# A change to a kernel

A Trainium2 kernel in Tile for eight cores. Each change is traced through the code before it is run; then its result is given, and at the end why.

## The inputs

From the reference program:

~~~python
D_MODEL = 1024
BATCH = 1
SEQ = 512
DEPTH = 2
MIX_WIDTH = D_MODEL
CONV_WIDTH = MIX_WIDTH // 2
CONV_GROUPS = 8
CONV_K = 3
RET_HEADS = 4
RET_WIDTH = MIX_WIDTH - CONV_WIDTH
RET_HEAD_DIM = RET_WIDTH // RET_HEADS
CHUNK = 128
D_FF = 4 * D_MODEL
ROPE_BASE = 10000.0
EPS = 1e-6
N_MOD = 6
IN_SIZES = (CONV_WIDTH, CONV_WIDTH, CONV_WIDTH, RET_WIDTH, RET_WIDTH, RET_WIDTH, RET_WIDTH)
IN_COLS = sum(IN_SIZES)
IN_SPLITS = [int(s) for s in np.cumsum(IN_SIZES)[:-1]]
kernel_name = "hybrid_shortconv_retention_adaln_trunk"
_drawn_inputs = setup_float32
def setup_float32(seed: int = 0) -> dict:
    key = jax.random.key(0)
    ks = jax.random.split(key, 14)
    f32 = jnp.float32
    x = jax.random.normal(ks[0], (BATCH, SEQ, D_MODEL), f32)
    c = jax.random.normal(ks[1], (BATCH, D_MODEL), f32)
    norm1_g = 1.0 + 0.05 * jax.random.normal(ks[2], (DEPTH, D_MODEL), f32)
    w_in = jax.random.normal(ks[3], (DEPTH, D_MODEL, IN_COLS), f32) * D_MODEL ** -0.5
    conv_w = jax.random.normal(ks[4], (DEPTH, CONV_K, CONV_WIDTH), f32) * CONV_K ** -0.5
    ret_norm_g = 1.0 + 0.05 * jax.random.normal(ks[5], (DEPTH, RET_WIDTH), f32)
    w_out = jax.random.normal(ks[6], (DEPTH, MIX_WIDTH, D_MODEL), f32) * MIX_WIDTH ** -0.5
    norm2_g = 1.0 + 0.05 * jax.random.normal(ks[7], (DEPTH, D_MODEL), f32)
    w_up = jax.random.normal(ks[8], (DEPTH, D_MODEL, D_FF), f32) * D_MODEL ** -0.5
    w_down = jax.random.normal(ks[9], (DEPTH, D_FF, D_MODEL), f32) * D_FF ** -0.5
    w_ada = jax.random.normal(ks[10], (DEPTH, D_MODEL, N_MOD * D_MODEL), f32) * (0.5 * D_MODEL ** -0.5)
    b_ada = 0.02 * jax.random.normal(ks[11], (DEPTH, N_MOD * D_MODEL), f32)
    final_g = 1.0 + 0.05 * jax.random.normal(ks[12], (D_MODEL,), f32)
    return {"x": x, "c": c, "norm1_g": norm1_g, "w_in": w_in, "conv_w": conv_w,
            "ret_norm_g": ret_norm_g, "w_out": w_out, "norm2_g": norm2_g,
            "w_up": w_up, "w_down": w_down, "w_ada": w_ada, "b_ada": b_ada,
            "final_g": final_g}
def setup_float32(seed=0):
    import zlib
    import numpy as np
    out = dict(_drawn_inputs(seed))
    spreads = {}
    factors = {'ret_norm_g': 5.365}
    for name, (base, spread) in spreads.items():
        noise = np.random.default_rng([zlib.crc32(name.encode()), seed]).standard_normal(out[name].shape)
        drawn = base * np.exp(spread * noise) if base else spread * noise
        out[name] = __import__('jax').numpy.asarray(drawn.astype(out[name].dtype))
    for name, factor in factors.items():
        out[name] = (out[name] * factor).astype(out[name].dtype)
    return out
def setup_inputs():
    return {k: jnp.asarray(v).astype(jnp.bfloat16) for k, v in setup_float32(0).items()}
~~~

## The kernel

This version passes the check below. Parts that the changes do not touch are left out, as marked.

~~~python
import math
import numpy as np
import concourse.bass as bass
from concourse import mybir
BF = mybir.dt.bfloat16
F32 = mybir.dt.float32
ALU = mybir.AluOpType
ACT = mybir.ActivationFunctionType
P = 128
MM = 0.068
D = 1024
T = 512
NC = 4
EPS = 1e-6
BUFS = {"hs": 4, "y": 4, "r": 3, "sq": 4, "row": 4, "rms": 3, "ln": 3, "rc": 4, "gt": 4, "qk": 4, "G1": 4, "cv": 3, "G2": 4, "ge": 4, "xb": 4, "t1": 3, "t2": 3, "vr": 3, "vm": 4, "sT": 3, "osq": 3, "otmp": 3, "orstd": 3}
NBUFS = {"in": 2, "pr": 1, "ff": 3, "misc": 2}
# ... lines 17 to 25 stand in the diff
    }
def _tables():
    import ml_dtypes
    d = 128
    inv = 10000.0 ** (-np.arange(0, d, 2, dtype=np.float64) / d)
# ... lines 31 to 38 stand in the diff
    dec = np.zeros((4, P, 4, P))
# ... lines 40 to 50 stand in the diff
        self.idx, self.eng, self.dur, self.fn, self.deps, self.prio, self.alloc = idx, eng, dur, fn, deps, prio, alloc
        self.start = self.end = None
        self.at = prio
        self.link = None
class Plan:
    SAME = {"PE": 0.0, "DVE": 0.12, "ACT": 0.15, "POOL": 0.05, "SP": 0.0, "DMA": 0.0, "CLOCK": 0.0}
    def __init__(self):
        self.tasks = []
        self.slots = {}
    def slot(self, tag):
        rec = {"tag": tag, "readers": []}
        return rec
    def add(self, eng, dur, fn, deps, prio, alloc=None, reads=()):
        norm = []
        for d in deps:
# ... lines 66 to 68 left out
            if lat is None:
                lat = self.SAME[eng] if t.eng == eng else (0.22 if t.eng == "ACT" else 0.14)
            norm.append((t, lat))
        t = Task(len(self.tasks), eng, dur, fn, norm, prio, alloc)
        for rec in reads:
            rec["readers"].append(t)
        self.tasks.append(t)
        return t
    def order(self, nbufs):
# ... lines 78 to 94 left out
        def ready(t):
# ... lines 96 to 100 left out
            if t.link is not None and len(sent) >= 4:
                done = sent[-4].link.end
# ... lines 103 to 114 left out
        while left:
# ... lines 116 to 137 left out
            if t.link is not None:
                sent.append(t)
            if t.alloc is not None:
                users[t.alloc["tag"]].append(t.alloc)
            todo[e].remove(t)
            if not todo[e]:
                del todo[e]
            left -= 1
        return sorted(self.tasks, key=lambda t: (t.start, t.idx))
def kernel(tc, ins, outs):
# ... lines 148 to 157 stand in the diff
    with es:
        res = es.enter_context(tc.sbuf_pool(name="res", bufs=1))
        wk = es.enter_context(tc.sbuf_pool(name="wk", bufs=3))
        pp = es.enter_context(tc.psum_pool(name="pp", bufs=8))
        def R(shape, dt, name, tag=None):
            return res.tile(shape, dt, name=name, tag=tag or name)
        def W(shape, dt, tag):
            return wk.tile(shape, dt, name=tag, tag=tag, bufs=BUFS.get(tag, 2))
        def PS(tag, name):
            return pp.tile([P, 512], F32, name=name, tag=tag, bufs=NBUFS[tag])
        def PSB(tag, name):
            return pp.tile([P, 1024], BF, name=name, tag=tag, bufs=NBUFS[tag])
# ... lines 170 to 178 stand in the diff
        nc.vector.memset(onesm[:], 1.0 / 128.0)
        epst = R([P, 1], F32, "epst")
        nc.vector.memset(epst[:], EPS)
        stat = R([P, 16 * P], BF, "stat")
        nc.vector.memset(stat[:], 0.0)
        zrow = R([P, 1280], BF, "zrow")
        nc.gpsimd.memset(zrow[:], 0.0)
        bpad = R([P, 4, P], BF, "bpad")
        nc.vector.memset(bpad[:], 0.0)
# ... lines 188 to 202 stand in the diff
        wout = [R([P, 8, P], BF, f"wout{l}") for l in range(2)]
        wup = [R([P, 8, 512], BF, "wup0"), None]
        wdn = [R([P, 4, D], BF, "wdn0"), None]
        wa2 = R([P, 8, 768], BF, "wa2", tag="wa2")
        mb = R([P, 8, 4], F32, "mb")
        mc = R([P, 8, 6], F32, "mc")
        yall = [[R([P, 8, P], BF, f"yall{l}_{c}") for c in range(NC)] for l in range(2)]
        h2all = [[R([P, 8, P], BF, f"h2all{l}_{c}") for c in range(NC)] for l in range(2)]
        rs = [[R([P, 8, P], BF, f"rs{l}_{c}") for c in range(NC)] for l in range(2)]
        h1 = [[R([P, 8, P], BF, f"h1_{l}_{c}") for c in range(NC)] for l in range(2)]
        fin = [R([P, 8, P], BF, f"fin{c}") for c in range(NC)]
        ssall = [R([P, 8, 1], F32, f"ssall{c}") for c in range(NC)]
# ... lines 215 to 217 left out
        xres = R([P, NC, P], F32, "xres")
        VT = R([P, 16], F32, "VT")
        own = {}
        st = {}
        plan = Plan()
        free_sems = []
        own_cols = bass.ds(pid * 128, P)
        loads = []
        pace = [0.0, 0.0]
# ... lines 227 to 236 stand in the diff
                    tc.add_manual_dep(inst.ins, prev[0].ins.name, gate_info, reason="bounds the loads in flight")
                    return inst
            box = [None]
            insts.append(box)
            if pace[1]:
                pace[0] += pace[1]
                gate = plan.add("CLOCK", 0.0, None, [], pace[0])
                deps = (*deps, gate)
                plain = fn
                def fn():
                    inst = plain()
                    if last_pe[0] is not None:
                        tc.add_manual_dep(inst.ins, last_pe[0].ins.name, gate_info, reason="paces the weight loads")
                    return inst
            final = fn
            def fn():
                box[0] = final()
            q = plan.add("SP", 0.46, fn, deps, 0)
            t = plan.add("DMA", dur, None, [(q, 0.7)], 0)
            loads.append(t)
            return (t, 1.0)
# ... lines 258 to 300 stand in the diff
        def load_wup(l):
            for k in range(8):
                L["wup", l] = load(0.4, dma(lambda k=k: wup[l][:, k, :], ins["w_up"][l][k * P:(k + 1) * P, :]))
        def load_wdn(l, deps=()):
            for k in range(4):
# ... lines 306 to 313 stand in the diff
        def bcast(dst, src, pat, dur, deps, prio, kind="repeat"):
            def fn():
                sem = free_sems.pop(0)
                d = dst()
                inc = own["cc"].remote_dma_broadcast_einops(d, src(), remote_sem=sem, **{kind: pat})
                own["cc"].wait_inc(sem, inc, acquire=[d])
            b = plan.add("POOL", 0.08, fn, deps, prio)
            t = plan.add("DMA", dur, None, [(b, 0.33)], prio)
# ... lines 322 to 324 left out
        PE, DVE, ACTE = "PE", "DVE", "ACT"
        add = plan.add
        act = nc.scalar.activation
        vec = nc.vector
        def mm(o, lhsT, rhs, start, stop):
            last_pe[0] = nc.tensor.matmul(o, lhsT, rhs, start=start, stop=stop)
        sidx = [0]
        def stats(key, src, dep, prio, tag="misc"):
# ... lines 333 to 335 left out
            def f_sq():
                d["sq"] = W([P, P], BF, "sq")
                act(d["sq"][:], src(), ACT.Square)
            t1 = add(ACTE, 0.2, f_sq, dep, prio)
            rec = plan.slot(tag)
            def f_mm():
                d["ps"] = PS(tag, "pst")
                mm(d["ps"][:, 0:P], ones[:], d["sq"][:], True, True)
            t2 = add(PE, MM, f_mm, [t1], prio, alloc=rec)
# ... lines 345 to 351 left out
        def ln_ms(key, prio, tag="misc"):
# ... lines 353 to 358 left out
            t1 = add(PE, MM, f_mm, [r], prio, alloc=rec)
# ... lines 360 to 362 left out
            t2 = add(ACTE, 0.25, f_ln, [t1], prio, reads=[rec])
# ... lines 364 to 369 left out
        def rcol(key, prio, tag="misc"):
# ... lines 371 to 376 left out
            t1 = add(PE, 0.05, f_mm, [r], prio, alloc=rec)
            def f_a():
                d["rc"] = W([P, 1], F32, "rc")
                act(d["rc"][:], d["ps"][:, 0:1], ACT.Ln, bias=epst[:, 0:1], scale=1.0 / D)
                act(d["rc"][:], d["rc"][:], ACT.Exp, scale=-0.5)
            t2 = add(ACTE, 0.5, f_a, [t1], prio, reads=[rec])
            return d, t2
        d0 = {}
        rx = plan.slot("misc")
        def f():
            d0["px"] = PSB("misc", "px")
            for c in range(NC):
                nc.tensor.transpose(d0["px"][:, c * P:(c + 1) * P], xo[:, c, :], ident)
        t_px = add(PE, 0.45, f, [L["xo"], L["const0"]], 0, alloc=rx)
        rc_ = plan.slot("misc")
        def f():
            d0["pc"] = PSB("misc", "pc")
            nc.tensor.transpose(d0["pc"][:, 0:8], crow[:], ident[0:8, 0:8])
        t_pc = add(PE, 0.12, f, [L["crow"], L["const0"]], 0, alloc=rc_)
        ce = R([P, 8], F32, "ce")
        cact = R([P, 8], BF, "cact")
        def f():
            act(ce[:], d0["pc"][:, 0:8], ACT.Exp, scale=-1.0)
            act(ce[:], ce[:], ACT.Ln, bias=1.0)
            act(ce[:], ce[:], ACT.Exp, scale=-1.0)
        t_ce = add(ACTE, 0.6, f, [t_pc], 0, reads=[rc_])
        t_cact = add(DVE, 0.1, lambda: vec.tensor_tensor(out=cact[:], in0=d0["pc"][:, 0:8], in1=ce[:], op=ALU.mult), [t_ce], 0, reads=[rc_])
        sq0 = R([P, 512], BF, "sq0")
        row0 = R([1, 512], BF, "row0")
        ln0 = R([P, 512], F32, "ln0")
# ... lines 407 to 415 stand in the diff
            dd = {}
            rec = plan.slot("ff")
            def f(sl=sl, dd=dd):
                dd["ps"] = PS("ff", "ps0")
                mm(dd["ps"][:, sl], ones[:], sq0[:, sl], True, True)
            t = add(PE, n_ / 1200.0, f, [t_sq[g], t_r0.get("p")], q, alloc=rec)
            t_r0["p"] = t
            t = add(ACTE, 0.06 + n_ / 1200.0, lambda sl=sl, dd=dd: act(row0[:, sl], dd["ps"][0:1, sl], ACT.Copy), [t, t_r0.get("r")], q, reads=[rec])
            t_r0["r"] = t
            got = bcast(lambda sl=sl: stat[0:8, sl], lambda sl=sl: row0[:, sl], "R p f -> S (R p) f", 0.02, [t], q)
            rec2 = plan.slot("ff")
            def f(sl=sl, dd=dd):
                dd["ps1"] = PS("ff", "ps1")
                mm(dd["ps1"][:, sl], ones[:], stat[:, sl], True, True)
            t = add(PE, n_ / 1200.0, f, [got], q, alloc=rec2)
            t_ps1 = t
            t = add(ACTE, 0.1 + n_ / 1000.0, lambda sl=sl, dd=dd: act(ln0[:, sl], dd["ps1"][:, sl], ACT.Ln, bias=epst[:, 0:1], scale=1.0 / D), [t, t_r0.get(0)], q, reads=[rec2])
            t_r0[g] = add(ACTE, 0.1 + n_ / 1000.0, lambda sl=sl: act(ln0[:, sl], ln0[:, sl], ACT.Exp, scale=-0.5), [t], q)
        sidx[0] = 4
        rw = plan.slot("in")
        def f():
            warm = PS("in", "warm")
            for k in range(7):
                mm(warm[:], stat[:, 512:640], stat[:, 512:1024], True, True)
        add(PE, 3.0, f, [t_ps1], 50, alloc=rw)
        ra = plan.slot("misc")
        def f():
            d0["pa"] = PS("misc", "pa")
            for m in (1, 0):
                for k in range(8):
                    mm(d0["pa"][:, m:m + 1], was[m][:, k, :], cact[:, k:k + 1], k == 0, k == 7)
# ... lines 447 to 473 stand in the diff
            def f(c=c, d=d):
                rr = ln0[:, c * P:(c + 1) * P]
                vec.scalar_tensor_tensor(out=rr, in0=xres[:, c, :], scalar=a1[:], in1=rr, op0=ALU.mult, op1=ALU.mult)
                d["hs"] = W([P, P], BF, "hs")
                vec.tensor_scalar(out=d["hs"][:], in0=rr, scalar1=vs[:, 2:3], scalar2=None, op0=ALU.add)
            t = add(DVE, 0.55, f, [t_r0[min(c, 1)], t_a1, t_xres], c + 2)
            rcv["h1", 0, c] = bcast(lambda c=c: h1[0][c][:], lambda d=d: d["hs"][:], AG, 0.73, [t], c + 2)
        def gemv(dst, wt, nt, boff, name, wdep, prio):
            d = {}
            rec = plan.slot("misc")
            prev = t_cact
            for m in range(nt):
                def f(m=m):
                    if m == 0:
                        d["ps"] = PS("misc", "ps_" + name)
                    ps = d["ps"]
                    for k in range(8):
                        mm(ps[:, m:m + 1], wt[:, k, m * P:(m + 1) * P], cact[:, k:k + 1], k == 0, False)
                    mm(ps[:, m:m + 1], zrow[:, boff + m * P:boff + (m + 1) * P], ones[:, 0:1], False, True)
                prev = add(PE, 0.3, f, [prev, wdep], prio, alloc=rec if m == 0 else None)
            def f():
                d["src"] = R([P, nt], F32, "src_" + name)
                vec.tensor_copy(d["src"][:], d["ps"][:, 0:nt])
            t = add(DVE, 0.07, f, [prev], prio, reads=[rec])
            return bcast(dst, lambda: d["src"][:], AG, 0.06, [t], prio), prev
        def bias_cols(tiles, sh, name, deps, prio):
# ... lines 500 to 502 left out
            t = add(DVE, 0.07, lambda: vec.tensor_copy(shb[:], sh()), deps, prio)
# ... lines 504 to 519 left out
            def f():
                d["pt"] = PSB("misc", "pbt")
                for m in range(4):
                    nc.tensor.transpose(d["pt"][:, m * P:(m + 1) * P], bpad[:, m, :], ident)
# ... lines 524 to 528 left out
            def f():
                vec.tensor_copy(o[:].rearrange("p (m o) -> p m o", o=1), full[:].rearrange("p r m -> p (r m)").rearrange("p (m j) -> p m j", j=8)[:, :, bass.ds(pid_v, 1)])
# ... lines 531 to 552 left out
                def f(q=q):
                    if q == 0:
                        alloc_win1(m)
                    return nc.sync.dma_start(out=win[1][m][:, 2 * q:2 * q + 2, :], in_=w_in[1][2 * q * P:(2 * q + 2) * P, bass.ds(offs[m], P)].rearrange("(k p) c -> p k c", p=P))
# ... lines 557 to 561 left out
            def f(k=k):
                if k == 0:
                    wup[1] = R([P, 8, 768], BF, "wup1", tag="wa2")[:, :, 0:512]
                return nc.sync.dma_start(out=wup[1][:, k, :], in_=ins["w_up"][1][k * P:(k + 1) * P, :])
# ... lines 566 to 568 left out
                def f(k=k, hh=hh):
                    if k == 0 and hh == 0:
                        alloc_wdn1()
                    return nc.sync.dma_start(out=wdn[1][:, k, 512 * hh:512 * hh + 512], in_=ins["w_down"][1][k * P:(k + 1) * P, 512 * hh:512 * hh + 512])
# ... lines 573 to 576 left out
        def f():
            vec.scalar_tensor_tensor(out=ac[:, 0:1], in0=oc[:, 1:2], scalar=1.0, in1=VT[:, 1:2], op0=ALU.add, op1=ALU.mult)
            vec.scalar_tensor_tensor(out=ac[:, 1:2], in0=oc[:, 4:5], scalar=1.0, in1=VT[:, 3:4], op0=ALU.add, op1=ALU.mult)
# ... lines 580 to 587 left out
        def f():
            vec.tensor_scalar(out=dg[:, 0, :], in0=ident, scalar1=own["g2", 1], scalar2=None, op0=ALU.mult)
            vec.tensor_scalar(out=dg[:, 1, :], in0=ident, scalar1=VT[:, 4:5], scalar2=None, op0=ALU.mult)
        t = add(DVE, 0.3, f, [t_mc, t_vt], P_C + 20)
        rr_ = plan.slot("misc")
        def f():
            d0["prow"] = PS("misc", "prow")
            mm(d0["prow"][:, 0:256], ones[:], dg[:].rearrange("p a b -> p (a b)"), True, True)
        t = add(PE, 0.14, f, [t], P_C + 20, alloc=rr_)
        own["rowt"] = add(ACTE, 0.27, lambda: act(rowt[:].rearrange("p a b -> p (a b)"), d0["prow"][:, 0:256], ACT.Copy), [t], P_C + 20, reads=[rr_])
        kr = [[None] * NC for _ in range(2)]
        vv = [[None] * NC for _ in range(2)]
        done = {}
        def IN(l, c):
# ... lines 602 to 617 left out
            def f():
                d["pvg"] = PS("in", "pvg")
                for k in range(8):
                    mm(d["pvg"][:, 128:256], win[l][3][:, k, :], h[:, k, :], k == 0, lo and k == 7)
            t = add(PE, 8 * MM, f, [got, L["win", l, 3]], p + 0.1, alloc=rg)
            def f():
                for k in range(8):
                    mm(d["pvg"][:, 0:128], h[:, k, :], win[l][2][:, k, :], k == 0 and lo, lo and k == 7)
            tv = add(PE, 8 * MM, f, [got, t, L["win", l, 2]], p + 0.2)
            if lo:
                def f():
                    d["qk"] = W([P, 2, P], BF, "qk")
                    act(d["qk"][:].rearrange("p a b -> p (a b)"), d["pqk"][:, 0:256], ACT.Copy)
                d["t_qk"] = add(ACTE, 0.27, f, [tq], p + 0.3, reads=[rq])
                def f():
                    d["g"] = W([P, P], BF, "gt")
                    act(d["g"][:], d["pvg"][:, 128:256], ACT.Copy)
                d["t_g"] = add(ACTE, 0.16, f, [t], p + 0.5, reads=[rg])
            else:
# ... lines 637 to 642 left out
                def f():
                    for m in range(2):
                        mm(d["pqk"][:, m * P:(m + 1) * P], br[:, m, :], dl["rms"][:], False, m == 1)
                tq = add(PE, 2 * MM, f, [tq, t_rms, t_br], p + 0.15)
                def f():
                    mm(d["pvg"][:, 128:256], br[:, 3, :], dl["rms"][:], False, False)
                    mm(d["pvg"][:, 0:128], dl["rms"][:], br[:, 2, :], False, True)
                tv = add(PE, 2 * MM, f, [tv, t_rms, t_br], p + 0.25)
                def f():
                    d["qk"] = W([P, 2, P], BF, "qk")
                    vec.tensor_tensor(out=d["qk"][:], in0=d["pqk"][:, 0:256].rearrange("p (a b) -> p a b", a=2), in1=dl["r"][:].unsqueeze(1).to_broadcast([P, 2, P]), op=ALU.mult)
                d["t_qk"] = add(DVE, 0.34, f, [tq, t_r], p + 0.3, reads=[rq])
                def f():
                    d["g"] = W([P, P], BF, "gt")
                    vec.tensor_tensor(out=d["g"][:], in0=d["pvg"][:, 128:256], in1=dl["r"][:], op=ALU.mult)
                d["t_g"] = add(DVE, 0.2, f, [tv, t_r], p + 0.5, reads=[rg])
            def f():
                d["vr"] = W([P, P], BF, "vr")
                d["vm"] = W([P, 1], F32, "vm")
                sc = 1.0 if lo else dc["rc"][:, 0:1]
                act(d["vr"][:], d["pvg"][:, 0:128], ACT.Copy, scale=sc, accum_out=d["vm"][:])
# ... lines 664 to 671 stand in the diff
            rp = plan.slot("pr")
            def f():
# ... lines 674 to 691 stand in the diff
            def f():
                d["psc"] = PS("misc", "psc")
                for j in range(c + 1):
                    mm(d["psc"][:, j * P:(j + 1) * P], kr[l][j][:, 1, :], kr[l][c][:, 0, :], True, True)
# ... lines 696 to 702 stand in the diff
                for j in range(c + 1):
                    mm(d["pr"][:, 256:384], vv[l][j][:], d["sT"][:, j * P:(j + 1) * P], j == 0, j == c)
            t_o = add(PE, (c + 1) * MM, f, [t] + [done["v", l, j] for j in range(c + 1)], p + 0.5, alloc=rp)
            def f():
                d["osq"] = W([P, P], BF, "osq")
                act(d["osq"][:], d["pr"][:, 256:384], ACT.Square)
            t = add(ACTE, 0.16, f, [t_o], p + 0.5, reads=[rp])
            t_var = add(PE, MM, lambda: mm(d["pr"][:, 384:512], onesm[:], d["osq"][:], True, True), [t], p + 0.6)
            def f():
                d["rstd"] = W([P, P], F32, "rstd")
                act(d["rstd"][:], d["pr"][:, 384:512], ACT.Ln, bias=epst[:, 0:1])
            t = add(ACTE, 0.25, f, [t_var], p + 0.6, reads=[rp])
            t_rstd = add(ACTE, 0.2, lambda: act(d["rstd"][:], d["rstd"][:], ACT.Exp, scale=-0.5), [t], p + 0.6)
            def f():
                d["e"] = W([P, P], F32, "ge")
                act(d["e"][:], d["g"][:], ACT.Exp, scale=-1.0)
            t = add(ACTE, 0.2, f, [d["t_g"]], p + 0.4)
            t = add(ACTE, 0.2, lambda: act(d["e"][:], d["e"][:], ACT.Ln, bias=1.0), [t], p + 0.4)
            t = add(ACTE, 0.2, lambda: act(d["e"][:], d["e"][:], ACT.Exp, scale=-1.0), [t], p + 0.4)
            def f():
                d["G1"] = W([P, P], BF, "G1")
                vec.scalar_tensor_tensor(out=d["G1"][:], in0=d["g"][:], scalar=VT[:, 5 + l:6 + l], in1=d["e"][:], op0=ALU.mult, op1=ALU.mult)
# ... lines 725 to 738 stand in the diff
            t_g2 = add(DVE, 0.135, f, [t, d["t_g"]], p + 0.45)
            def f():
                d["tmp"] = W([P, P], F32, "otmp")
                vec.tensor_tensor(out=d["tmp"][:], in0=d["pr"][:, 256:384], in1=d["G1"][:], op=ALU.mult)
            t = add(DVE, 0.2, f, [t_o, t_g1], p + 0.6, reads=[rp])
            t = add(DVE, 0.2, lambda: vec.tensor_tensor(out=d["tmp"][:], in0=d["tmp"][:], in1=d["rstd"][:], op=ALU.mult), [t, t_rstd], p + 0.6)
            def f():
                d["y"] = W([P, P], BF, "y")
                vec.tensor_tensor(out=d["y"][:], in0=d["tmp"][:], in1=d["G2"][:], op=ALU.add)
            t = add(DVE, 0.2, f, [t, t_g2], p + 0.6)
            rcv["y", l, c] = bcast(lambda: yall[l][c][:], lambda: d["y"][:], AG, 0.73, [t], p + 0.6)
        def send_x(l, c, key, scale, dst, t, deps, p):
            d = {}
            def f():
                d["hs"] = W([P, P], BF, "hs")
                vec.tensor_scalar(out=d["hs"][:], in0=xres[:, c, :], scalar1=scale, scalar2=None, op0=ALU.mult)
            t2 = add(DVE, 0.2, f, [t, *deps], p)
            r = bcast(dst, lambda: d["hs"][:], AG, 0.73, [t2], p)
            stats((key, l, c), lambda: xres[:, c, :], [t], p)
            return r, t2
        def OUT(l, c):
            p = prio_of(l, c, 3)
            d = {}
            rec = plan.slot("misc")
            def f():
                d["po"] = PS("misc", "pout")
                for k in range(8):
                    mm(d["po"][:, 0:P], wout[l][:, k, :], yall[l][c][:, k, :], k == 0, k == 7)
            t = add(PE, 8 * MM, f, [rcv["y", l, c], L["wout", l]], p, alloc=rec)
            t = add(DVE, 0.26, lambda: vec.scalar_tensor_tensor(out=xres[:, c, :], in0=d["po"][:, 0:P], scalar=own["g1", l], in1=xres[:, c, :], op0=ALU.mult, op1=ALU.add), [t, t_mod[l], done.get(("x", c))], p, reads=[rec])
            done["x", c] = t
            if l == 1:
                def f():
                    d["xb"] = W([P, P], BF, "xb")
                    act(d["xb"][:], xres[:, c, :], ACT.Copy)
                t2 = add(ACTE, 0.2, f, [t], p + 8)
                rx2 = plan.slot("misc")
                def f():
                    d["px"] = PSB("misc", "pxt")
                    nc.tensor.transpose(d["px"][:, 0:P], d["xb"][:], ident)
                t2 = add(PE, MM, f, [t2], p + 8, alloc=rx2)
                def f():
                    st["xt", c] = R([P, P], F32, f"xt{c}")
                    act(st["xt", c][:], d["px"][:, 0:P], ACT.Copy)
                done["xt", c] = add(ACTE, 0.16, f, [t2], p + 8, reads=[rx2])
            rcv["h2", l, c], _ = send_x(l, c, "s2", own["a2", l], lambda: h2all[l][c][:], t, [], p)
        def UP(l, c):
# ... lines 786 to 802 left out
            for hh in range(2):
                sl = slice(hh * 256, hh * 256 + 256)
# ... lines 805 to 816 left out
                def f(hh=hh, sl=sl):
                    if hh == 0:
                        d["u2"] = W([P, 512], BF, "u2")
                    vec.tensor_tensor(out=d["u2"][:, sl], in0=d["u"][:, sl], in1=d["u"][:, sl], op=ALU.mult)
                d["t_u"].append(add(DVE, 0.2, f, tb, p))
        def DN(l, c):
# ... lines 823 to 825 left out
            for part, ms in enumerate(((0, 1, 2, 3), (4, 5), (6, 7))):
# ... lines 827 to 837 left out
                def f(part=part, ms=ms):
                    if part == 0:
                        d["part"] = W([P, 8, P], BF, "part")
                    dst = d["part"][:, ms[0]:ms[-1] + 1, :].rearrange("p a b -> p (a b)")
                    src = d["pd", part][:, 0:len(ms) * P]
# ... lines 843 to 854 left out
            def f():
                d["s1"] = W([P, 4, P], BF, "s1")
                vec.tensor_tensor(out=d["s1"][:], in0=r[:, 0:4, :], in1=r[:, 4:8, :], op=ALU.add)
            t = add(DVE, 0.34, f, [rcv["rs", l, c]], p)
            def f():
                d["s2"] = W([P, 2, P], F32, "s2")
                vec.tensor_tensor(out=d["s2"][:], in0=d["s1"][:, 0:2, :], in1=d["s1"][:, 2:4, :], op=ALU.add)
            t = add(DVE, 0.25, f, [t], p)
            def f():
                d["s3"] = W([P, P], F32, "s3")
                vec.tensor_tensor(out=d["s3"][:], in0=d["s2"][:, 0, :], in1=d["s2"][:, 1, :], op=ALU.add)
# ... lines 866 to 869 left out
        def LAST(c, d, r, p):
# ... lines 871 to 873 left out
                def f():
                    d["s1"] = W([P, 4, P], BF, "s1")
                    vec.tensor_tensor(out=d["s1"][:], in0=r[:, 0:4, :], in1=r[:, 4:8, :], op=ALU.add)
                got = add(DVE, 0.34, f, [got], p)
                n_ = 4
            def f():
                d["pz"] = PS("misc", "pz")
                src = r if n_ == 8 else d["s1"]
# ... lines 882 to 884 left out
            def f():
                d["z"] = W([P, P], F32, "z")
                vec.tensor_tensor(out=d["z"][:], in0=d["pz"][:, 0:P], in1=rowt[:, 0, :], op=ALU.mult)
            t = add(DVE, 0.2, f, [t, own["rowt"]], p, reads=[rec])
            t = add(DVE, 0.2, lambda: vec.tensor_tensor(out=d["z"][:], in0=d["z"][:], in1=st["xt", c][:], op=ALU.add), [t, done["xt", c]], p)
            def f():
                d["zs"] = W([P, P], BF, "zs")
                d["ss"] = W([P, 1], F32, "ss")
                act(d["zs"][:], d["z"][:], ACT.Square, accum_out=d["ss"][:])
            ts = add(ACTE, 0.3, f, [t], p)
            def f():
                d["xg"] = W([P, P], BF, "xg")
                vec.tensor_tensor(out=d["xg"][:], in0=d["z"][:], in1=rowt[:, 1, :], op=ALU.mult)
# ... lines 898 to 900 left out
            def f():
                d["rc"] = W([P, 1], F32, "rcf")
                vec.tensor_reduce(out=d["rc"][:], in_=ssall[c][:].rearrange("p r o -> p (r o)"), axis=mybir.AxisListType.X, op=ALU.add)
            t = add(DVE, 0.08, f, [gots], p)
            def f():
                act(d["rc"][:], d["rc"][:], ACT.Ln, bias=epst[:, 0:1], scale=1.0 / D)
                act(d["rc"][:], d["rc"][:], ACT.Exp, scale=-0.5)
            t = add(ACTE, 0.4, f, [t], p)
            ot = fin[c][:].rearrange("p r f -> p (r f)")
            t1 = add(DVE, 0.36, lambda: vec.tensor_scalar(out=ot[:, 0:768], in0=ot[:, 0:768], scalar1=d["rc"][:, 0:1], scalar2=None, op0=ALU.mult), [got, t], p)
            t2 = add(ACTE, 0.4, lambda: act(ot[:, 768:1024], ot[:, 768:1024], ACT.Copy, scale=d["rc"][:, 0:1]), [got, t], p)
# ... lines 912 to 917 left out
        nsem = 2 + 9 * NC + 2 + 4 * NC
# ... lines 919 to 925 left out
~~~

## The check

Each version is built for the chip and then run in the instruction-level simulator with its race detector on. The run must end, and the outputs must be finite and agree with the reference within bounds. A version can fail by a data race, a semaphore race, a deadlock, NaN or inf, wrong values, a read of memory that it has not written, or a refusal by the build. The simulator fills memory that was never written with NaN and refuses most reads of bytes that still belong to an earlier tile. Tile gives a tile its slot at its first write; tiles of one tag take their slots in the order in which the code first writes them, while other ready work may be reordered; a deadlock over slots is found when the kernel is built.

## Change 1, to the kernel above

~~~diff
--- before.py
+++ after.py
@@ -17,9 +17,17 @@
 BASE = (10.0, 40.0)
 STEP = 7.0
 MIX = 0.3
+CONV_ON_POOL = (0,)
+PACE = (21.0, 0.9)
 CORES = ("core_a", "core_b", "hbm")
 def input_shard_spec():
     return {
+        "x": (None, None, CORES),
+        "norm1_g": (None, CORES),
+        "norm2_g": (None, CORES),
+        "final_g": (CORES,),
+        "ret_norm_g": (None, CORES[1:]),
+        "conv_w": (None, None, CORES[1:]),
         "w_out": (None, None, CORES),
         "w_up": (None, None, CORES),
         "w_down": (None, CORES, None),
@@ -31,8 +39,11 @@
     ang = np.arange(T, dtype=np.float64)[None, :] * inv[:, None]
     cos = np.concatenate([np.cos(ang), np.cos(ang)], 0)
     sin = np.concatenate([np.sin(ang), np.sin(ang)], 0)
-    sin[64:] *= -1.0
-    const = np.concatenate([np.eye(P), cos, sin], 1).astype(ml_dtypes.bfloat16)
+    rot = np.zeros((P, P))
+    for m in range(64):
+        rot[m + 64, m] = -1.0
+        rot[m, m + 64] = 1.0
+    const = np.concatenate([np.eye(P), rot, cos, sin], 1).astype(ml_dtypes.bfloat16)
     lg = np.log1p(-np.exp2(-5.0 - np.arange(4)))
     j = np.arange(P)[:, None]
     i = np.arange(P)[None, :]
@@ -40,11 +51,13 @@
     for h in range(4):
         for b in range(4):
             diff = 128 * (3 - b) + i - j
-            dec[h, :, b, :] = np.where(diff >= 0, np.exp(lg[h] * np.maximum(diff, 0)), 0.0) * d ** -0.5 / 128.0
-    role = np.zeros((8, P, 2), np.float32)
-    role[4:, :, 0] = 1.0
-    role[:4, :, 1] = 1.0
-    return const, dec.astype(ml_dtypes.bfloat16), role
+            dec[h, :, b, :] = np.where(diff >= 0, np.exp(lg[h] * np.maximum(diff, 0)), 0.0) * d ** -0.5 / -128.0
+    per = np.zeros((8, P, 514))
+    for c in range(8):
+        per[c, :, 0:512] = dec[c % 4].reshape(P, 512)
+        per[c, :, 512] = c >= 4
+        per[c, :, 513] = c < 4
+    return const, per.astype(ml_dtypes.bfloat16)
 class Task:
     __slots__ = ("eng", "dur", "fn", "deps", "prio", "alloc", "at", "link", "start", "end", "idx")
     def __init__(self, idx, eng, dur, fn, deps, prio, alloc):
@@ -148,10 +161,9 @@
     nc = tc.nc
     out = outs[0]
     G = [list(range(8))]
-    const_np, dec_np, role_np = _tables()
+    const_np, dec_np = _tables()
     const_d = nc.inline_tensor(const_np, name="tab_const")
     dec_d = nc.inline_tensor(dec_np, name="tab_dec")
-    role_d = nc.inline_tensor(role_np, name="tab_role")
     x, w_in = ins["x"], ins["w_in"]
     from contextlib import ExitStack
     es = ExitStack()
@@ -170,9 +182,7 @@
         nc.scalar.preload_act_table_set("natural_log_exp_and_others")
         pid = nc.sync.partition_id()
         hi = nc.s_assert_within(pid >> 2, 0, 1, skip_runtime_bounds_check_because="a core index below 8 shifted right by 2 is 0 or 1")
-        head = nc.s_assert_within(pid & 3, 0, 3, skip_runtime_bounds_check_because="two low bits")
         pid_v = nc.vector.partition_id()
-        pid_a = nc.scalar.partition_id()
         ones = R([P, P], BF, "ones")
         nc.vector.memset(ones[:], 1.0)
         onesm = R([P, P], BF, "onesm")
@@ -188,15 +198,15 @@
         pbuf = [R([P, 2 + T], BF, f"pbuf{l}") for l in range(2)]
         for l in range(2):
             nc.vector.memset(pbuf[l][:, 0:2], 0.0)
-        const = R([P, 1152], BF, "const")
+        const = R([P, 1280], BF, "const")
         ident = const[:, 0:128]
-        cosT = const[:, 128:640]
-        sinT = const[:, 640:1152]
+        rotm = const[:, 128:256]
+        cosT = const[:, 256:768]
+        sinT = const[:, 768:1280]
         crow = R([8, P], BF, "crow")
         xo = R([P, NC, P], BF, "xo")
         V2 = R([32, P], BF, "V2")
-        role = R([P, 2], F32, "role")
-        dec = R([P, 4, P], BF, "dec")
+        dec = R([P, 514], BF, "dec")
         was = [R([P, 8, P], BF, f"was{m}", tag=f"xw{m}") for m in range(2)]
         win = [[R([P, 8, P], BF, f"win0_{m}") for m in range(4)], [None] * 4]
         wa1 = R([P, 8, 512], BF, "wa1", tag="wa1")
@@ -227,10 +237,11 @@
         last_pe = [None]
         insts = []
         gate_info = mybir.DependencyInfo(mybir.DependencyClass.Sync, mybir.DependencyReason.DATA)
+        flight = [3]
         def load(dur, fn, deps=()):
-            if len(loads) >= 5:
-                deps = (*deps, (loads[-5], 1.0))
-                prev = insts[len(loads) - 5]
+            if len(loads) >= flight[0]:
+                deps = (*deps, (loads[-flight[0]], 1.0))
+                prev = insts[len(loads) - flight[0]]
                 inner = fn
                 def fn():
                     inst = inner()
@@ -258,43 +269,39 @@
         def dma(dst, src):
             return lambda: nc.sync.dma_start(out=dst(), in_=src)
         L = {}
-        V1 = R([32, P], BF, "V1")
         wa_v = ins["w_ada"][0].rearrange("(k p) (m c) -> p k m c", p=P, m=6)
         def load_a(dur, fn, lag=0.8):
             q = plan.add("ACT", 0.4, fn, [], -200)
             return (plan.add("DMA", dur, None, [(q, lag)], 0), 1.0)
         def dma_a(dst, src):
             return lambda: nc.scalar.dma_start(out=dst(), in_=src)
-        L["xo"] = load(0.73, dma(lambda: xo[:], x[0, :, own_cols].rearrange("(n p) d -> p n d", p=P)))
-        L["const0"] = load_a(0.18, dma_a(lambda: const[:, 0:128], const_d[:, 0:128]))
+        L["xo"] = load(0.37, dma(lambda: xo[:], x[0].rearrange("(p n) d -> p n d", n=NC)))
+        L["const0"] = load_a(0.18, dma_a(lambda: const[:, 0:256], const_d[:, 0:256]))
         L["crow"] = load_a(0.02, dma_a(lambda: crow[:], ins["c"][0].rearrange("(k p) -> k p", p=P)))
+        load_a(0.01, dma_a(lambda: V2[0:2, :], ins["norm1_g"][:, :]))
+        load_a(0.01, dma_a(lambda: V2[2:4, :], ins["norm2_g"][:, :]))
+        load_a(0.01, dma_a(lambda: V2[4:5, :], ins["final_g"][:].rearrange("(o p) -> o p", o=1)))
+        load_a(0.01, dma_a(lambda: V2[5:7, :], ins["ret_norm_g"][:, :]))
+        L["v2"] = load_a(0.01, dma_a(lambda: V2[7:13, :], ins["conv_w"][:, :, :].rearrange("l k p -> (l k) p")))
         for m in (1, 0):
-            L["was", m] = load(1.46, dma(lambda m=m: was[m][:], wa_v[:, :, m, own_cols]))
-        cols_a = bass.ds(pid_a * 128, P)
-        load_a(0.01, dma_a(lambda: V1[0:1, :], ins["norm1_g"][0:1, cols_a]), 2.0)
-        L["v0"] = load_a(0.01, dma_a(lambda: V1[1:3, :], ins["b_ada"][0].rearrange("(m c) -> m c", m=6)[0:2, cols_a]), 2.0)
+            for q in range(2):
+                L["was", m] = load(0.73, dma(lambda m=m, q=q: was[m][:, 4 * q:4 * q + 4, :], wa_v[:, 4 * q:4 * q + 4, m, own_cols]))
+        L["v0"] = load(0.01, dma(lambda: V2[13:15, :], ins["b_ada"][0].rearrange("(m c) -> m c", m=6)[0:2, own_cols]))
         offs = [pid * 128 + 512 + hi * 512, pid * 128 + 1024 + hi * 512, pid * 128 + 2048, pid * 128 + hi * 2560]
         def load_win(l, m, n, deps=()):
             s_ = 8 // n
             for q in range(n):
                 L["win", l, m] = load(1.46 / n, dma(lambda q=q: win[l][m][:, q * s_:(q + 1) * s_, :], w_in[l][q * s_ * P:(q + 1) * s_ * P, bass.ds(offs[m], P)].rearrange("(k p) c -> p k c", p=P)), deps)
-        load_win(0, 0, 4)
-        load_win(0, 1, 4)
-        load_win(0, 3, 4)
-        load_win(0, 2, 4)
-        load(0.01, dma(lambda: V2[0:2, :], ins["norm1_g"][:, own_cols]))
-        load(0.01, dma(lambda: V2[2:4, :], ins["norm2_g"][:, own_cols]))
-        load(0.01, dma(lambda: V2[4:5, :], ins["final_g"][own_cols].rearrange("(o p) -> o p", o=1)))
-        load(0.01, dma(lambda: V2[5:7, :], ins["ret_norm_g"][:, bass.ds(head * 128, P)]))
-        load(0.01, dma(lambda: V2[7:13, :], ins["conv_w"][:, :, bass.ds(head * 128, P)].rearrange("l k p -> (l k) p")))
-        L["vs"] = load(0.05, dma(lambda: role[:], role_d[bass.ds(pid, 1)].rearrange("o p b -> p (o b)")))
-        for hh in range(2):
-            L["tab"] = load(0.4, dma(lambda hh=hh: const[:, 128 + 512 * hh:640 + 512 * hh], const_d[:, 128 + 512 * hh:640 + 512 * hh]))
-        L["dec"] = load(0.4, dma(lambda: dec[:], dec_d[bass.ds(head, 1)].rearrange("o p b i -> p (o b) i")))
+        load_win(0, 0, 2)
+        load_win(0, 1, 2)
+        L["tab"] = load(0.79, dma(lambda: const[:, 256:1280], const_d[:, 256:1280]))
+        load_win(0, 3, 2)
+        L["dec"] = L["vs"] = load(0.4, dma(lambda: dec[:], dec_d[bass.ds(pid, 1)].rearrange("o p b -> p (o b)")))
+        load_win(0, 2, 2)
         load(0.01, dma(lambda: zrow[0:1, 0:512], ins["b_ada"][0:1, bass.ds(pid * 512 + 2048, 512)]))
         load(0.01, dma(lambda: zrow[0:1, 512:1280], ins["b_ada"][1:2, bass.ds(pid * 768, 768)]))
-        for k in range(8):
-            L["wa1"] = load(0.4, dma(lambda k=k: wa1[:, k, :], ins["w_ada"][0][k * P:(k + 1) * P, bass.ds(pid * 512 + 2048, 512)]))
+        for k in range(0, 8, 2):
+            L["wa1"] = load(0.79, dma(lambda k=k: wa1[:, k:k + 2, :], ins["w_ada"][0][k * P:(k + 2) * P, bass.ds(pid * 512 + 2048, 512)].rearrange("(k p) c -> p k c", p=P)))
         def load_wout(l):
             for q in range(4):
                 L["wout", l] = load(0.36, dma(lambda q=q: wout[l][:, 2 * q:2 * q + 2, :], ins["w_out"][l][2 * q * P:(2 * q + 2) * P, :].rearrange("(k p) c -> p k c", p=P)))
@@ -306,8 +313,10 @@
                 for hh in range(2):
                     L["wdn", l] = load(0.4, dma(lambda k=k, hh=hh: wdn[l][:, k, 512 * hh:512 * hh + 512], ins["w_down"][l][k * P:(k + 1) * P, 512 * hh:512 * hh + 512]), deps)
         load_wout(0)
-        load_wup(0)
-        pace[0], pace[1] = 20.0, 0.75
+        for k in range(0, 8, 2):
+            L["wup", 0] = load(0.79, dma(lambda k=k: wup[0][:, k:k + 2, :], ins["w_up"][0][k * P:(k + 2) * P, :].rearrange("(k p) c -> p k c", p=P)))
+        flight[0] = 5
+        pace[0], pace[1] = PACE
         load_wdn(0)
         for k in range(8):
             L["wa2"] = load(0.6, dma(lambda k=k: wa2[:, k, :], ins["w_ada"][1][k * P:(k + 1) * P, bass.ds(pid * 768, 768)]))
@@ -407,9 +416,14 @@
         t_r0 = {}
         groups = (slice(0, 128), slice(128, 512))
         t_sq = []
+        def xview(sl):
+            v = d0["px"][:, 0:512].rearrange("p (n q) -> p q n", n=NC)
+            return v[:, sl.start // NC:sl.stop // NC, :]
+        def q4(ap):
+            return ap.rearrange("p (q n) -> p q n", n=NC)
         for g, sl in enumerate(groups):
-            t_sq.append(add(ACTE, 0.2 + 0.14 * g, lambda sl=sl: act(sq0[:, sl], d0["px"][:, sl], ACT.Square), [t_px, *t_sq], 0.05 + 0.05 * g, reads=[rx]))
-        t_xres = add(DVE, 0.6, lambda: vec.tensor_copy(xres[:].rearrange("p c t -> p (c t)"), d0["px"][:, 0:512]), [t_px, *t_sq], 0.5, reads=[rx])
+            t_sq.append(add(ACTE, 0.2 + 0.14 * g, lambda sl=sl: act(q4(sq0[:, sl]), xview(sl), ACT.Square), [t_px, *t_sq], 0.05 + 0.05 * g, reads=[rx]))
+        t_xres = add(DVE, 0.6, lambda: vec.tensor_copy(q4(xres[:].rearrange("p c t -> p (c t)")), xview(slice(0, 512))), [t_px, *t_sq], 0.5, reads=[rx])
         for g, sl in enumerate(groups):
             q = 0.05 + 0.05 * g
             n_ = (128, 384)[g]
@@ -447,27 +461,23 @@
         t_pa = add(PE, 0.45, f, [t_cact, L["was", 0], L["was", 1]], 0.2, alloc=ra)
         rv = plan.slot("in")
         def f():
-            d0["pv1"] = PSB("in", "pv1")
-            nc.tensor.transpose(d0["pv1"][:, 0:3], V1[0:3, :], ident[0:3, 0:3])
-        t_pv = add(PE, 0.1, f, [L["v0"], L["const0"], t_pa], 0.1, alloc=rv)
+            d0["pv"] = PSB("in", "pv")
+            nc.tensor.transpose(d0["pv"][:, 0:15], V2[0:15, :], ident[0:15, 0:15])
+        t_pv = add(PE, 0.1, f, [L["v0"], L["v2"], L["const0"], t_pa], 0.1, alloc=rv)
         vs = R([P, 4], F32, "vs")
         a1 = R([P, 1], F32, "a1_0")
         def f():
-            vec.tensor_copy(vs[:, 0:2], d0["pv1"][:, 1:3])
+            vec.tensor_copy(vs[:, 0:2], d0["pv"][:, 13:15])
             vec.tensor_tensor(out=vs[:, 2:4], in0=d0["pa"][:, 0:2], in1=vs[:, 0:2], op=ALU.add)
-            vec.scalar_tensor_tensor(out=a1[:], in0=vs[:, 3:4], scalar=1.0, in1=d0["pv1"][:, 0:1], op0=ALU.add, op1=ALU.mult)
+            vec.tensor_copy(VT[:, 0:13], d0["pv"][:, 0:13])
+            vec.scalar_tensor_tensor(out=a1[:], in0=vs[:, 3:4], scalar=1.0, in1=d0["pv"][:, 0:1], op0=ALU.add, op1=ALU.mult)
         t_a1 = add(DVE, 0.4, f, [t_pa, t_pv], 0.1, reads=[ra, rv])
-        rv2 = plan.slot("misc")
-        def f():
-            d0["pv"] = PSB("misc", "pv")
-            nc.tensor.transpose(d0["pv"][:, 0:13], V2[0:13, :], ident[0:13, 0:13])
-        t_pv2 = add(PE, 0.1, f, [L["vs"], t_pa], 3, alloc=rv2)
-        def f():
-            pv = d0["pv"]
-            vec.tensor_copy(VT[:, 0:5], pv[:, 0:5])
-            vec.tensor_scalar(out=VT[:, 5:7], in0=pv[:, 5:7], scalar1=role[:, 0:1], scalar2=None, op0=ALU.mult)
-            vec.tensor_scalar(out=VT[:, 7:13], in0=pv[:, 7:13], scalar1=role[:, 1:2], scalar2=None, op0=ALU.mult)
-        t_vt = add(DVE, 0.35, f, [t_pv2, L["vs"]], 3, reads=[rv2])
+        role = R([P, 2], F32, "role")
+        def f():
+            vec.tensor_copy(role[:], dec[:, 512:514])
+            vec.tensor_scalar(out=VT[:, 5:7], in0=VT[:, 5:7], scalar1=role[:, 0:1], scalar2=None, op0=ALU.mult)
+            vec.tensor_scalar(out=VT[:, 7:13], in0=VT[:, 7:13], scalar1=role[:, 1:2], scalar2=None, op0=ALU.mult)
+        t_vt = add(DVE, 0.35, f, [t_a1, L["vs"]], 3)
         rcv = {}
         for c in range(NC):
             d = {}
@@ -664,8 +674,8 @@
             t = add(ACTE, 0.25, f, [tv, None if lo else t_rc], p + 1, reads=[rg])
             def f():
                 vv[l][c] = R([P, P], BF, f"v{l}_{c}")
-                vec.tensor_scalar(out=vv[l][c][:], in0=d["vr"][:], scalar1=128.0, scalar2=d["vm"][:, 0:1], op0=ALU.mult, op1=ALU.subtract)
-            done["v", l, c] = add(DVE, 0.13, f, [t], p + 1)
+                act(vv[l][c][:], d["vr"][:], ACT.Identity, scale=-128.0, bias=d["vm"][:, 0:1])
+            done["v", l, c] = add(ACTE, 0.2, f, [t], p + 1)
         def RA(l, c):
             p = prio_of(l, c, 1)
             d = st["in", l, c]
@@ -674,18 +684,20 @@
                 d["t1"] = W([P, 2, P], BF, "t1")
                 vec.tensor_tensor(out=d["t1"][:], in0=d["qk"][:], in1=cosT[:, c * P:(c + 1) * P].unsqueeze(1).to_broadcast([P, 2, P]), op=ALU.mult)
             t1 = add(DVE, 0.2, f, [d["t_qk"], L["tab"]], p)
-            t2 = []
-            for hh in range(2):
-                def f(hh=hh):
-                    if hh == 0:
-                        d["t2"] = W([P, 2, P], BF, "t2")
-                    dst, src = slice(64 * hh, 64 * hh + 64), slice(64 - 64 * hh, 128 - 64 * hh)
-                    vec.tensor_tensor(out=d["t2"][dst], in0=d["qk"][src], in1=sinT[src, c * P:(c + 1) * P].unsqueeze(1).to_broadcast([64, 2, P]), op=ALU.mult)
-                t2.append(add(DVE, 0.2, f, [d["t_qk"], L["tab"]], p))
+            def f():
+                d["t2"] = W([P, 2, P], BF, "t2")
+                vec.tensor_tensor(out=d["t2"][:], in0=d["qk"][:], in1=sinT[:, c * P:(c + 1) * P].unsqueeze(1).to_broadcast([P, 2, P]), op=ALU.mult)
+            t2 = add(DVE, 0.2, f, [d["t_qk"], L["tab"]], p)
+            rr = plan.slot("misc")
+            def f():
+                d["prot"] = PS("misc", "prot")
+                mm(d["prot"][:, 0:256], ident, d["t1"][:].rearrange("p a b -> p (a b)"), True, False)
+                mm(d["prot"][:, 0:256], rotm, d["t2"][:].rearrange("p a b -> p (a b)"), False, True)
+            t = add(PE, 4 * MM, f, [t1, t2], p, alloc=rr)
             def f():
                 kr[l][c] = R([P, 2, P], BF, f"qkr{l}_{c}")
-                vec.tensor_tensor(out=kr[l][c][:], in0=d["t1"][:], in1=d["t2"][:], op=ALU.add)
-            t_k = add(DVE, 0.2, f, [t1, *t2], p)
+                act(kr[l][c][:].rearrange("p a b -> p (a b)"), d["prot"][:, 0:256], ACT.Copy)
+            t_k = add(ACTE, 0.27, f, [t], p, reads=[rr])
             done["k", l, c] = t_k
             n = (c + 1) * P
             rsc = plan.slot("misc")
@@ -696,7 +708,7 @@
             t = add(PE, (c + 1) * MM, f, [done["k", l, j] for j in range(c + 1)], p + 0.3, alloc=rsc)
             def f():
                 d["sT"] = W([P, 512], BF, "sT")
-                vec.tensor_tensor(out=d["sT"][:, 0:n], in0=d["psc"][:, 0:n], in1=dec[:].rearrange("p b i -> p (b i)")[:, 512 - n:512], op=ALU.mult)
+                vec.tensor_tensor(out=d["sT"][:, 0:n], in0=d["psc"][:, 0:n], in1=dec[:, 512 - n:512], op=ALU.mult)
             t = add(DVE, 0.07 + 0.133 * (c + 1), f, [t, L["dec"]], p + 0.3, reads=[rsc])
             def f():
                 d["pr"] = PS("pr", "pr")
@@ -725,14 +737,15 @@
             t_g1 = add(DVE, 0.26, f, [t, t_vt], p + 0.4)
             pb = pbuf[l]
             w0 = 7 + 3 * l
-            t = add(DVE, 0.135, lambda: vec.tensor_tensor(out=pb[:, 2 + c * P:2 + (c + 1) * P], in0=d["qk"][:, 0, :], in1=d["qk"][:, 1, :], op=ALU.mult), [d["t_qk"]], p + 0.45)
+            eng, ce_, cost = ("POOL", nc.gpsimd, (0.4, 0.4, 0.5)) if l in CONV_ON_POOL else (DVE, vec, (0.135, 0.16, 0.26))
+            t = add(eng, cost[0], lambda: ce_.tensor_tensor(out=pb[:, 2 + c * P:2 + (c + 1) * P], in0=d["qk"][:, 0, :], in1=d["qk"][:, 1, :], op=ALU.mult), [d["t_qk"]], p + 0.45)
             done["pb", l, c] = t
             def f():
                 d["cv"] = W([P, P], BF, "cv")
-                vec.tensor_scalar(out=d["cv"][:], in0=pb[:, c * P:c * P + P], scalar1=VT[:, w0:w0 + 1], scalar2=None, op0=ALU.mult)
-            t = add(DVE, 0.13, f, [t, t_vt, done.get(("pb", l, c - 1))], p + 0.45)
+                ce_.tensor_scalar(out=d["cv"][:], in0=pb[:, c * P:c * P + P], scalar1=VT[:, w0:w0 + 1], scalar2=None, op0=ALU.mult)
+            t = add(eng, cost[1], f, [t, t_vt, done.get(("pb", l, c - 1))], p + 0.45)
             for kk in (1, 2):
-                t = add(DVE, 0.2, lambda kk=kk: vec.scalar_tensor_tensor(out=d["cv"][:], in0=pb[:, c * P + kk:c * P + kk + P], scalar=VT[:, w0 + kk:w0 + kk + 1], in1=d["cv"][:], op0=ALU.mult, op1=ALU.add), [t], p + 0.45)
+                t = add(eng, cost[2], lambda kk=kk: ce_.scalar_tensor_tensor(out=d["cv"][:], in0=pb[:, c * P + kk:c * P + kk + P], scalar=VT[:, w0 + kk:w0 + kk + 1], in1=d["cv"][:], op0=ALU.mult, op1=ALU.add), [t], p + 0.45)
             def f():
                 d["G2"] = W([P, P], BF, "G2")
                 vec.tensor_tensor(out=d["G2"][:], in0=d["g"][:], in1=d["cv"][:], op=ALU.mult)
~~~

### Trace

1. Hunks, in order.
 - Constants: `CONV_ON_POOL`, `PACE`. Six more inputs become sharded.
 - `_tables`: a `rot` matrix, `sin` unsigned, decay over -128, role columns folded into `per` [8,128,514].
 - Setup: `head`, `pid_a`, `role_d` and `V1` go; `const` widens to 1280; `dec` becomes [P,514].
 - `load`: in-flight bound `flight`, 3 and later 5. The small vectors, but for the two `b_ada` rows, load on the ACT queue into `V2`; `was`, `win`, `wa1`, `wup` load in other pieces.
 - `xo` is loaded four rows to a partition; `xview`/`q4` reorder it.
 - One 15-row transpose `pv` (tag "in") replaces two; `VT` is filled in two tasks.
 - `v` moves to ACT with its sign flipped; rotary goes through PSUM tag "misc" (`prot`); layer 0's convolution moves to Pool.

2. Sharding. `x` on its last axis gives each core [1,512,128]; `norm1_g`, `norm2_g` give [2,128]; `final_g` [128]; `ret_norm_g` and `conv_w` over `CORES[1:]` give 512/4 = 128 columns. Does core order match `pid`? `w_out` was already split over `CORES`, and its output was added to `x[0, :, own_cols]` with `own_cols` at `pid*128`. The passing code therefore needs shard index = pid, with `core_a` as the high bit, and `CORES[1:]` is then pid & 3, the old `head`. `b_ada` is not in the printed spec additions and is still indexed by `own_cols`.

3. x order. `"(p n) d -> p n d"`, n=4, puts row 4p+n at partition p. The transpose for c writes px column c*128+p = x[4p+c]. `xview` reads `(n q) -> p q n`, so element (q,n) is x[4q+n]; `q4` writes it at column 4q+n, the token number. Group 0: q 0:32, 32*4 = 128. Group 1: q 32:128, 96*4 = 384. The xres copy: q 0:128, 512. Shapes agree, and 512 bf16 columns fit the bank. The strided PSUM reads are bf16 at element alignment, which the Trainium skill's page "PSUM — Partial Sum Buffer" allows for ScalarE and VectorE. The outputs go to SBUF, so PSUM's 4-byte write rule does not arise.

4. Tables. Widths 128+128+512+512 = 1280; `rotm` 128:256, cos 256:768, sin 768:1280. The loads 0:256 and 256:1280 cover it all. `dec[c % 4].reshape(P, 512)` keeps [j, b, i] order, so `dec[:, 512 - n:512]` is the old flattened slice. Columns 512 and 513 are 1 for c>=4 and c<4, the old role columns 0 and 1.

5. Does the sign flip leave a wrong output? `act(..., ACT.Identity, scale=-128.0, bias=vm)` gives vm - 128*vr, the negative of the old v. The decay divides by -128, so sT is negated as well, and `vv.T @ sT` has the old sign. `vm` is a [P,1] F32 operand from `accum_out`, written in the preceding task `t`. The Trainium skill's page "ScalarE: Activation LUTs" lists identity among the functions present in every set, so the preloaded set serves.

6. Rotary. A matmul gives sum_j rot[j,i]*t2[j]. For i<64 only j=i+64, value -1: -qk[i+64]*sin. For i>=64, j=i-64, value +1. Unsigned sin is equal in both halves, so this matches the old signed form. `ident` with start True, stop False, then `rotm` False, True over the same 256 fp32 columns (1 KiB of one bank): the first clears, the second adds. `kr` is read out on ACT into a whole [P,2,P] tile before `psc` reads it (`done["k", l, j]`).

7. Can the extra "misc" tile deadlock over its 2 slots? PE writes it in one task from `t1`, `t2`, which need no PSUM slot; one ACT task, `reads=[rr]`, frees it and waits only for PE. The allocation and its reader are registered with the plan. The body of `order` is partly left out. Banks remain 2+1+3+2 = 8.

8. `load` with flight 3. At load index 3, `loads[-3]` is index 0 and `insts[len(loads)-3]` is `insts[0]`, since `insts` and `loads` have equal length on entry. A middle load i pairs with i-3. After `flight[0] = 5`, `len` exceeds 5 and the pair is i-5. `prev[0]` is filled because the planned dependency places the earlier issue first. All gates point backward, so no cycle comes from them.

9. Pieces. `was`: 4q:4q+4 for q=0,1 covers 8. `load_win` n=2: s_=4, rows 0:512 and 512:1024. `wa1` and `wup[0]`: k=0,2,4,6, rows k*128 to (k+2)*128, so every k is filled. Consumers name only the last piece in the plan. Could the earlier piece be emitted after them? All loads are added on SP with priority 0 and rising index, and where both pieces have a gate, piece i-1's gate is the load before piece i's gate. The selection lines are partly left out; the printed ones show no inversion.

10. `V2`. Rows 0:2, 2:4, 4:5, 5:7, 7:13 come from ACT, 13:15 from SP: exactly the 15 rows transposed, and `t_pv` names `v0`, `v2` and `const0`. The other three ACT loads are added before `v2` on that queue, each with priority -200; Tile's byte tracking orders the actual reads. Columns: 13:15 are biases 0 and 1 (shift, scale), added to `pa[:, 0:2]`; column 0 is norm1 of layer 0, used in `a1`. The odd count of 15 zeroes only the spare half-word after it, which is unread.

11. `VT`. `t_a1` writes 0:13 unscaled; `t_vt`, after it, scales 5:7 and 7:13 once each. Could a reader take the unscaled columns? G1 names `t_vt`; the first conv step names `t_vt`, and the later taps follow it in chain. `role` is copied from `dec[:, 512:514]` in the same DVE task, after `L["vs"]`, now the `dec` load.

12. Pool convolution. Operands `qk`, `pbuf`, `cv`, `VT` are all in SBUF, so the no-PSUM rule is kept. The Trainium skill warns that consecutive Pool instructions do not synchronise the Q7 cores; here each lane reads only its own partition, and shifts are along the free axis. The halo comes from `pb` of c-1 or the DVE memset of columns 0:2, and Tile carries the cross-engine waits. `eng, ce_, cost` are locals of one `RA` call, so no late binding. Whether the builder takes `scalar_tensor_tensor` on Pool the Trainium skill does not say; nothing printed refuses it.

13. Does `cv` with 3 buffers lock, now that Pool can run ahead of DVE? A fourth `cv` needs chunk 0's G2. G2 runs on DVE at chunk 0's smaller priority and waits only for `cv` and `g`, so it is planned well before. Pool broadcasts queue among the convs in the same order on all cores, each needing only earlier data.

14. Space: `const` gains 256 bytes a partition, `V1` gives back 256, `dec` gains 4; `role` remains a [P,2] F32 tile. Growth is negligible.

15. No fault is found. The riskiest new access is the reordered token view, closed by `v[:, sl.start // NC:sl.stop // NC, :]` against `q4`; the next is the negated v, closed by `d ** -0.5 / -128.0`. What remains open is Pool's support for the fused op and the planner lines left out. The version is expected to pass.

Verdict before the run: it passes the check (chance of passing: 84 in 100).

### Result

The version was refused by the build.

~~~text
ValueError: I-474: Engine Pool is invalid for TensorScalarPtr instruction. Must be DVE. A scalar_tensor_tensor runs only on the Vector engine (DVE), and the compiler refuses the program. Use nc.vector.scalar_tensor_tensor
~~~

## Trying a fix

Step 12 left exactly this open: the message's Pool and scalar_tensor_tensor are the loop over `kk in (1, 2)`, where `ce_` is `nc.gpsimd` for layer 0. Each tap needs its multiply and add as separate Pool instructions; returning them to DVE would undo the move. Layer 1's `ce_` is `vec`; no other printed call uses Pool so.

~~~diff
--- before.py
+++ after.py
@@ -746,5 +746,14 @@
             t = add(eng, cost[1], f, [t, t_vt, done.get(("pb", l, c - 1))], p + 0.45)
             for kk in (1, 2):
-                t = add(eng, cost[2], lambda kk=kk: ce_.scalar_tensor_tensor(out=d["cv"][:], in0=pb[:, c * P + kk:c * P + kk + P], scalar=VT[:, w0 + kk:w0 + kk + 1], in1=d["cv"][:], op0=ALU.mult, op1=ALU.add), [t], p + 0.45)
+                def f(kk=kk):
+                    src = pb[:, c * P + kk:c * P + kk + P]
+                    wcol = VT[:, w0 + kk:w0 + kk + 1]
+                    if eng == "POOL":
+                        ct = W([P, P], F32, "ct")
+                        ce_.tensor_scalar(out=ct[:], in0=src, scalar1=wcol, scalar2=None, op0=ALU.mult)
+                        ce_.tensor_tensor(out=d["cv"][:], in0=ct[:], in1=d["cv"][:], op=ALU.add)
+                    else:
+                        ce_.scalar_tensor_tensor(out=d["cv"][:], in0=src, scalar=wcol, in1=d["cv"][:], op0=ALU.mult, op1=ALU.add)
+                t = add(eng, cost[2], f, [t], p + 0.45)
             def f():
                 d["G2"] = W([P, P], BF, "G2")
~~~

Layer 0 now issues only `tensor_scalar` and `tensor_tensor` on Pool. The product stays F32, so `cv` is still rounded once per tap. The tag "ct" has 2 buffers, 1024 bytes a partition, written and read within one task, so it cannot lock the slots. The main risk is that the instruction name TensorScalarPtr also covers a Pool `tensor_scalar` with a column scalar; the message's own remedy speaks only of the fused form. A fault hidden by the build refusal may also show. Chance of passing: 80 in 100.

The patched version passed the check.

The run confirms that the check accepts layer 0's taps once each multiply and add are separate, and that a Pool `tensor_scalar` with a column scalar builds; the patched version was not run on a chip. The patch cures the fault for the check and keeps the convolution on Pool. It gives up the fused tap and 1024 bytes a partition for "ct"; `cost[2]` still plans 0.5 for the two instructions.

## Why change 1 failed

The rule that decides the case is the builder's: the fused `scalar_tensor_tensor` is an instruction of the Vector engine alone. It comes from the message. Before the change these taps called `vec.scalar_tensor_tensor` in both layers, so the rule was kept without being tested. The passing run shows that the plain `tensor_scalar` and `tensor_tensor` of the same chain are accepted on Pool.

On a chip. The build refuses this version, so no program exists and nothing reaches a chip.

The trace in hindsight. Step 12 reached the deciding line and let it go with "nothing printed refuses it". The lack of a refusal was counted toward a pass, and step 15 carried it as merely open. The step checked memory, partitions and halo, but not whether the engine has the instruction.

The printed code gave a warning: before the change every printed `scalar_tensor_tensor` went through `vec`, and the change sends this op to Pool for the first time. That does not prove a refusal; someone who knows the builder's engine rules would have had it from `ce_.scalar_tensor_tensor` and `CONV_ON_POOL = (0,)`.

Step 5's sign arithmetic and step 6's rotary algebra recount correctly, and the patched version keeps both. Step 10 miscounts: four loads into `V2` (rows 0:2, 2:4, 4:5 and 5:7) are added before `v2` on the ACT queue, not three. Its conclusion that all fifteen rows are loaded still holds, and the slip has no part in the refusal.

To carry over. When a change moves a chain of vector operations to Pool, check each instruction of the chain separately for being allowed there: a `scalar_tensor_tensor` is refused on Pool and must stay on the Vector engine or be split into a `tensor_scalar` and a `tensor_tensor`.
